# A change to a kernel

A Trainium2 kernel in raw Bass. Each change is traced through the code before it is run; then its result is given, and at the end why.

## The inputs

From the reference program:

~~~python
D_MODEL = 1024
BATCH = 1
SEQ = 256
DEPTH = 2
CHUNK = 64
N_A_LAYERS = DEPTH // 2
N_B_LAYERS = DEPTH - N_A_LAYERS
A_HEADS = 8
A_HEAD_K = 128
A_HEAD_V = 128
A_QK_WIDTH = A_HEADS * A_HEAD_K
A_V_WIDTH = A_HEADS * A_HEAD_V
A_CONV = 4
A_CONV_WIDTH = 2 * A_QK_WIDTH + A_V_WIDTH
A_IN_WIDTH = 2 * A_QK_WIDTH + 2 * A_V_WIDTH + 2 * A_HEADS
B_HEADS = 16
B_HEAD_DIM = 64
B_WIDTH = B_HEADS * B_HEAD_DIM
LEFT_CHUNKS = 8
BAND = (LEFT_CHUNKS + 1) * CHUNK
REL_CLIP = 256
FFN_DIM = 2816
FFN_CONV = 3
EPS = 1e-6
NEG_INF = -1e30
DEPTH_2 = 1
CTX_LEN = 256
GRID_W = 64
RET_HEADS = 4
RET_DK = 128
RET_DV = 128
RET_CHUNK = 128
RET_W = RET_HEADS * RET_DV
RET_SCALE = RET_DK ** -0.5
ATT_HEADS = 8
ATT_KV_HEADS = 2
ATT_GROUP = ATT_HEADS // ATT_KV_HEADS
ATT_HD = 64
ATT_W = ATT_HEADS * ATT_HD
ATT_SCALE = ATT_HD ** -0.5
Q_BLOCK = 128
MIX_W = RET_W + ATT_W
D_FF = 4 * D_MODEL
ROPE_BASE = 10000.0
RQ_OFF = 0
RK_OFF = RQ_OFF + RET_HEADS * RET_DK
RG_OFF = RV_OFF + RET_W
def setup_inputs(seed=0):
    out = dict(first_inputs(seed))
    for name, value in second_inputs(seed + 1).items():
        if name != "x":
            out[name + "_2"] = value
    return out
def setup_inputs(seed=0):
    import zlib
    import numpy as np
    out = dict(_drawn_inputs(seed))
    spreads = {}
    factors = {'a_out_norm': 4.377,
     'kv_norm': 8.0,
     'b_norm': 8.0,
     'b_rel_bias': 4.945,
     'f_norm': 2.922,
     'f_conv_b': 5.925,
     'final_norm': 2.784,
     'norm1_g_2': 8.0,
     'norm2_g_2': 8.0,
     'ret_gn_g_2': 8.0,
     'q_norm_g_2': 8.0,
     'k_norm_g_2': 8.0,
     'final_norm_g_2': 2.738}
    for name, (base, spread) in spreads.items():
        noise = np.random.default_rng([zlib.crc32(name.encode()), seed]).standard_normal(out[name].shape)
        drawn = base * np.exp(spread * noise) if base else spread * noise
        out[name] = jnp.asarray(drawn.astype(out[name].dtype))
    for name, factor in factors.items():
        out[name] = (out[name] * factor).astype(out[name].dtype)
    return out
~~~

## The kernel

This version passes the check below. Parts that the changes do not touch are left out, as marked.

~~~python
from contextlib import ExitStack, contextmanager
import numpy as np
import concourse.bass as bass
from concourse import mybir
F32 = mybir.dt.float32
F32R = mybir.dt.float32r
ALU = mybir.AluOpType
ACT = mybir.ActivationFunctionType
AX = mybir.AxisListType.X
P = 128
SEQ = 256
TT = SEQ // P
D = 1024
KD = D // P
EPS = 1e-6
NEG = -1e30
A_HEADS, HK = 8, 128
QKV_TILES = 3 * A_HEADS
A_TAPS = 4
B_HEADS, BH = 16, 64
FF = 2816
F_TILES = FF // P
F_TAPS = 3
# ... lines 24 to 26 left out
CTX = 256
LEVELS = 6
RAW = 4
SPLIT = 4
BLOCKS = {}
_n = 0
for _name, _count in (("qkv", 12), ("z", 4), ("wo_a", 4), ("up0", 22), ("down0", 11),
                      ("k", 4), ("v", 4), ("q", 4), ("wo_b", 4), ("up1", 22), ("down1", 11),
                      ("win", 11), ("wo_c", 4), ("ff1", 16), ("ff2", 16)):
    BLOCKS[_name] = (_n, _count)
# ... lines 37 to 40 left out
BANK = {}
_e = 0
for _name, (_b, _count) in BLOCKS.items():
    BANK[_name] = _e
    if _name in ("down0", "down1", "ff2"):
# ... lines 46 to 53 left out
COLS = {}
_c = 0
for _name, _count in (("a_norm", 8), ("kv_norm", 8), ("b_norm", 8), ("f_norm0", 8), ("f_norm1", 8),
                      ("norm1", 8), ("norm2", 8), ("a_conv", A_TAPS * 24), ("f_conv0", F_TAPS * 44),
                      ("f_conv1", F_TAPS * 44), ("f_bias0", 44), ("f_bias1", 44), ("b_mod", 48)):
    COLS[_name] = (_c, _count)
    _c += _count
N_COLS = _c
CONSTS = {}
_c = 0
for _name, _count in (("ident", P), ("ones", P), ("tri", P), ("low", P), ("upT", P), ("join", 7 * P), ("join1T", P)):
# ... lines 65 to 68 left out
_c = 0
for _name, _count in (("fwd", 512), ("bwd", 512), ("ge", 512), ("le", 512), ("pos", 8),
                      ("rcos", 128), ("rsin", 128), ("acos", 64), ("asin", 64)):
# ... lines 72 to 74 left out
STAGED = {}
_s = 0
for _name in ("qkv", "wo_a", "up0", "wo_b", "up1", "wo_c", "ff1"):
    STAGED[_name] = _s
    _s += BLOCKS[_name][1]
STAT = {n: i for i, n in enumerate(("a", "f0", "kv", "f1", "ctx", "x2", "n1", "n2", "fin"))}
TURN = {n: i for i, n in enumerate(("a", "f0", "kv", "f1", "ctx", "n1", "n2"))}
# ... lines 82 to 87 stand in the diff
AUX = 4
TOK_HEAD = [(f, t) for f0 in (16, 8, 0) for f in (f0, f0 + 4) for t in range(TT)]
TOK_BANK = [(6, ()), (7, (("pw", 1),)), (6, (("act", 1),)), (7, (("act", 2),)),
# ... lines 91 to 97 left out
        self.eng, self.sem, self.n, self.base = eng, sem, 0, 0
    def put(self, ins):
        ins.then_inc(self.sem, 1)
        self.n += 1
        return self.n
    def wait(self, n):
        self.eng.wait_ge(self.sem, self.base + n)
    def do(self, ins):
        self.wait(self.put(ins))
# ... lines 107 to 114 left out
def turns(eng, count, body, steps=None, each=0, between=None, before_last=None):
# ... lines 116 to 136 left out
def one(m):
    return bass.ds(m, 1)
def build(nc, a, out):
    with ExitStack() as ctx:
        def sb(name, shape, dt=F32, where=ctx):
            return where.enter_context(nc.sbuf_tensor(name, shape, dt))
        def sem(name):
            return ctx.enter_context(nc.semaphore(name))
# ... lines 145 to 148 left out
        xH = sb("xH", [P, KD, SEQ], F32R)
        xL = sb("xL", [P, KD, SEQ], F32R)
        cols = sb("cols", [P, N_COLS])
        cst = sb("cst", [P, N_CONSTS])
        rows_a = sb("rows_a", [P, 152])
        stage = sb("stage", [P, 2, 2, SEQ])
        cv = sb("cv", [P, 2, 2, SEQ])
        gate1 = sb("gate1", [P, D])
        gate2 = sb("gate2", [P, D])
        modc = sb("modc", [P, MOD_TILES, 2])
        gs1 = sb("gs1", [P, KD, 2])
        gs2 = sb("gs2", [P, KD])
        ssq = sb("ssq", [P, TT])
# ... lines 162 to 167 stand in the diff
            with ExitStack() as s:
                if kib:
                    sb(f"pad_{names[0][0]}", [P, kib * 256], where=s)
                return [sb(*n, where=s) for n in names]
        xn, xv, qk_t, rv, sg, aqkv, cakv = place(
            0, ("xn", [P, TT, D]), ("xv", [P, KD, SEQ]), ("qk_t", [P, TT, D]), ("rv", [P, TT, 512]), ("sg", [P, TT, 512]),
# ... lines 174 to 179 stand in the diff
            ("xcL", [P, KD, SEQ], F32R), ("xvc", [P, KD, SEQ]), ("wt", [P, 2, 512]), ("tb", [P, N_TABLES]),
            ("rows_c", [P, 640]))
# ... lines 182 to 198 left out
        with ExitStack() as s:
            tok = sb("tok", [P, TT, QKV_TILES, HK], where=s)
            feat = sb("feat", [P, QKV_TILES, SEQ], where=s)
            T_ = sb("T_", [P, 16, P], where=s)
# ... lines 203 to 213 left out
            aH = sb("aH", [P, SPLIT, SEQ], F32R, where=s)
            aL = sb("aL", [P, SPLIT, SEQ], F32R, where=s)
# ... lines 216 to 219 left out
            kT = sb("kT", [P, KD, SEQ], where=s)
            qT = sb("qT", [P, KD, SEQ], where=s)
            vt = sb("vt", [P, TT, D], where=s)
            x2H = sb("x2H", [P, KD, SEQ], F32R, where=s)
            x2L = sb("x2L", [P, KD, SEQ], F32R, where=s)
            slab = sb("slab", [P, B_HEADS, SEQ], where=s)
            st_b = sb("st_b", [P, 2, 3, 8], where=s)
        ps = [ctx.enter_context(nc.psum_tensor(f"ps{b}", [P, 512], F32)) for b in range(8)]
# ... lines 228 to 232 left out
        late_in = sem("late_in")
# ... lines 234 to 237 left out
        unit_done = sem("unit_done")
        bank_free = sem("bank_free")
        unstaged = sem("unstaged")
        silu_done = sem("silu_done")
        prod_done = sem("prod_done")
        a_hi = sem("a_hi")
        a_lo = sem("a_lo")
        sq_done = sem("sq_done")
        ms_done = sem("ms_done")
        rstd_done = sem("rstd_done")
        xn_done = sem("xn_done")
# ... lines 249 to 254 stand in the diff
        act_s = sem("act_s")
        dve_s = sem("dve_s")
# ... lines 257 to 264 left out
        gate_dve = sem("gate_dve")
        gate_pe = sem("gate_pe")
        gate_act = sem("gate_act")
# ... lines 268 to 332 left out
        def U(name):
            return 2 * BLOCKS[name][0]
        def halves(x, l, odd):
            s = 1 << l
            if odd is None:
# ... lines 338 to 343 stand in the diff
        def col(name, k, n=1):
            return cols[:, COLS[name][0] + k:COLS[name][0] + k + n]
# ... lines 346 to 354 left out
            def feature_major(name, w, at):
                wk = w.rearrange("(k p) n -> p k n", p=P)
                def body(i, j):
                    for f in range(2):
                        unit(i, 8, U(name) + 2 * j + f, wk[:, :, bass.ds(at(i * 4 + j, f), P)], KD)
                turns(sp, BLOCKS[name][1], body)
            def token_major(name, w, c0):
                wk = w.rearrange("(k p) n -> p k n", p=P)
                def body(i, j):
                    for g in range(2):
                        unit(i, 8, U(name) + 2 * j + g,
                             wk[:, 4 * g:4 * g + 4, bass.ds((i * 4 + j) * 256 + (c0(j) if callable(c0) else c0), 256)], 4)
                turns(sp, BLOCKS[name][1], body)
            def rows_of(name, w):
                wk = w.rearrange("(k p) n -> k p n", p=P)
                def body(i, j):
                    unit(i, 4, U(name) + j,
                         wk[one(i * 4 + j)].rearrange("a p n -> p (a n)"), 1)
# ... lines 373 to 396 left out
        def _(pe):
            mm = nc.tensor.matmul
            def three(o, l, r, first, last, check=False):
                mm(o, l[0], r[0], start=first, stop=False, skip_group_check=check)
                mm(o, l[0], r[1], start=False, stop=False, skip_group_check=check)
                return mm(o, l[1], r[0], start=False, stop=last, skip_group_check=check)
            def bank(name, i, j):
                e = BANK[name] + j
                if not (isinstance(i, int) and e < 4):
                    pe.wait_ge(bank_free, i * 4 + (e - 3))
                return ps[e % 4]
# ... lines 408 to 429 stand in the diff
                            for k in range(4):
                                last = three(b[:, t * 256:(t + 1) * 256],
# ... lines 432 to 434 left out
                    last.then_inc(unit_done, 1)
            def token_major(name, x, after=None):
                def body(i, j):
                    token_block([bank(name, i, j)], i, U(name) + 2 * j, [x])
                    if after:
# ... lines 440 to 452 stand in the diff
                    w = w_unit(i, 4, U(name) + j)
                    pe.wait_ge(a_lo, i * 4 + (ACTS[name] + j + 1))
                    first, last = isinstance(i, int) and j == 0, isinstance(i, int) and j == count - 1
                    for t in range(TT):
                        for c in range(2):
# ... lines 458 to 464 stand in the diff
                    for k in range(KD):
                        o = (k % 2) * SEQ + t * P
                        tr = nc.tensor.transpose(ps[AUX + k // 2][:, o:o + P], rows[:, t, k * P:(k + 1) * P], ident)
# ... lines 468 to 474 stand in the diff
                    for t in range(TT):
                        mm(ps[7][:, 8 * t:8 * t + 8], K_["tri"], sm[:, 10, 8 * t:8 * t + 8], start=True, stop=True)
                    mm(ps[7][:, 16:24], K_["ones"], sm[:, 10, 0:8], start=True, stop=True).then_inc(g_sum, 1)
# ... lines 478 to 673 left out
            def mix_pe():
# ... lines 675 to 717 left out
                for j in range(4):
# ... lines 719 to 730 left out
                    else:
                        pe.wait_ge(y_rows, 2)
                        pe.wait_ge(s_exp, 16)
                        for b in range(2):
                            for f in range(2):
                                for t in range(TT):
                                    o = f * SEQ + t * P
                                    tr = nc.tensor.transpose(ps[4 + b][:, o:o + P], o_r[:, t, 2 * b + f], ident)
# ... lines 739 to 742 left out
                    for s in range(2):
                        for k in range(4):
                            v = (cakv[:, k, P + 64 * s:P + 64 * s + 64] if k < 2
# ... lines 746 to 752 stand in the diff
            pe.wait_ge(c_ready, 1)
            for k in range(KD):
# ... lines 755 to 760 left out
            last.then_inc(ba_done, 1)
            feature_major("qkv", X)
# ... lines 763 to 773 stand in the diff
            feature_major("q", [x2H, x2L])
# ... lines 775 to 783 stand in the diff
            e = BANK["win"]
            for y, m in enumerate(WIN_ORDER):
                xs = [X, [xcH, xcL]] if m in CTX_BLOCKS else [X]
                pe.wait_ge(bank_free, e + len(xs) - 4)
# ... lines 788 to 801 left out
        def _(act):
            st = Steps(act, act_s)
            fn = nc.scalar.activation
            def hi(i, per, c):
                if isinstance(i, int) and c >= UNITS:
                    return
                act.wait_ge(unit_in[c % RAW], i * (16 * per // RAW) + 16 * (c // RAW + 1))
                if not (isinstance(i, int) and c < SPLIT):
                    act.wait_ge(unit_done, i * per + (c - SPLIT + 1))
                fn(wH[:, c % SPLIT], raw[:, c % RAW], ACT.Copy).then_inc(hi_done, 1)
            def ahead(i, c):
                hi(i, 8, c + SPLIT)
                hi(i, 8, c + SPLIT + 1)
            def blocks(name, evacuate, after=None):
                def body(i, j):
                    act.wait_ge(unit_done, i * 8 + (U(name) + 2 * j + 2))
                    evacuate(i, j, ps[(BANK[name] + j) % 4]).then_inc(bank_free, 1)
                    ahead(i, U(name) + 2 * j)
# ... lines 820 to 825 stand in the diff
                        act.wait_ge(unstaged, STAGED[name] + 3)
                        for t in range(TT):
                            fn(xn[:, t, 0:768], h[:, t, 0:768], ACT.Square, accum_out=ssq_part[:, t:t + 1])
                staging(name, before=before, after=after)
                act.wait_ge(unstaged, STAGED[name] + 4)
                for t in range(TT):
                    fn(xn[:, t, 768:], h[:, t, 768:], ACT.Square, accum_out=ssq[:, t:t + 1]).then_inc(sq_done, 1)
            def staging(name, func=ACT.Copy, after=None, between=None, before=None, before_last=None):
# ... lines 834 to 851 left out
            def first_tiles(name):
                def parts():
                    made(name, SPLIT - 1)
                    for m in range(SPLIT):
                        fn(aH[:, m], act_a[:, m], ACT.Copy).then_inc(a_hi, 1)
                return parts
            def down(name, count):
                def part(i, j):
                    m = j + SPLIT
                    act.wait_ge(unit_done, i * 4 + (U(name) + j + 1))
                    fn(aH[:, m % SPLIT], act_a[:, one(i * 4 + m)].rearrange("p a n -> p (a n)"),
                       ACT.Copy).then_inc(a_hi, 1)
                def body(i, j):
                    hi(i, 4, U(name) + j + SPLIT)
# ... lines 866 to 887 stand in the diff
                act.wait_ge(turned, 4 * TURN[turn] + 2)
                for k in range(4):
# ... lines 890 to 897 left out
            def cp(o, i, **kw):
                return fn(o, i, ACT.Copy, **kw)
# ... lines 900 to 1058 left out
            def silu_a(i, j):
                n = STAGED["qkv"] + j
                act.wait_ge(unstaged, i * 4 + (n + 1))
                fn(feat[:, bass.ds((i * 4 + j) * 2, 2)], cv[:, n % 2], ACT.Silu).then_inc(silu_done, 1)
# ... lines 1063 to 1106 stand in the diff
            for y, m in enumerate(WIN_ORDER):
                act.wait_ge(unit_done, U("win") + 2 * y + 2)
                b = ps[e % 4][:].rearrange("p (t n) -> p t n", t=TT)
# ... lines 1110 to 1143 left out
                    decay(y - 7)
            mix_act()
            projected("wo_c")
# ... lines 1147 to 1153 stand in the diff
                return nc.gpsimd.tensor_tensor(o, i, mhalf[:, 0:i.shape[1]], ALU.pow)
            nc.gpsimd.memset(mhalf[:], -0.5).then_inc(pool_s, 1)
            pool.wait_ge(pool_s, 1)
# ... lines 1157 to 1207 left out
        def _(dve):
# ... lines 1209 to 1214 left out
            def rep(x, n):
                return x.unsqueeze(1).broadcast_to([x.shape[0], n, x.shape[1]])
# ... lines 1217 to 1220 left out
            def lo(i, per, c):
                if isinstance(i, int) and c >= UNITS:
                    return
                dve.wait_ge(hi_done, i * per + (c + 1))
                rest(wL[:, c % SPLIT], raw[:, c % RAW], wH[:, c % SPLIT]).then_inc(lo_done, 1)
            def ahead(i, c):
                lo(i, 8, c + SPLIT)
                lo(i, 8, c + SPLIT + 1)
# ... lines 1229 to 1240 left out
            def blocks(name, before=None, each=0, before_last=None, after=None):
                def body(i, j):
                    if before:
                        before(i, j)
                    ahead(i, U(name) + 2 * j)
                    if after:
                        after(j)
                turns(dve, BLOCKS[name][1], body, st, each, before_last=before_last)
            def free(name, i, j):
# ... lines 1250 to 1256 stand in the diff
                for t in range(TT):
                    if o is None:
# ... lines 1259 to 1278 stand in the diff
                    if bias:
                        v = ts(xv[:, k], src, gain(k), bias(k), ALU.mult, ALU.add)
# ... lines 1281 to 1286 left out
            def first_tiles(name):
                def parts():
                    for m in range(SPLIT):
                        dve.wait_ge(a_hi, ACTS[name] + m + 1)
                        rest(aL[:, m], act_a[:, m], aH[:, m]).then_inc(a_lo, 1)
                return parts
            def down(name, count, gate=None):
                def body(i, j):
                    lo(i, 4, U(name) + j + SPLIT)
                    m = j + SPLIT
                    dve.wait_ge(a_hi, i * 4 + (ACTS[name] + m + 1))
                    rest(aL[:, m % SPLIT], act_a[:, one(i * 4 + m)].rearrange("p a n -> p (a n)"),
                         aH[:, m % SPLIT]).then_inc(a_lo, 1)
# ... lines 1300 to 1312 stand in the diff
                            tmp = stage[:, c].rearrange("p a b -> p (a b)")
                            st.do(tt(tmp, b, gate[:, c * 512:(c + 1) * 512], ALU.mult))
                            b = tmp
                        tt(hc, hc, b, ALU.add).then_inc(res_done, 1)
            def residual(name, gate=None, after=None):
                def body(i, j):
# ... lines 1319 to 1321 left out
                    hc = h[:, :, bass.ds((i * 4 + j) * 256, 256)]
                    if gate is not None:
# ... lines 1324 to 1329 stand in the diff
                nc.vector.tensor_copy(ba, ps[AUX + 1][:, 0:32].rearrange("p (t n) -> p t n", t=TT)).then_inc(g_dve, 1)
                dve.wait_ge(g_dve, 1)
# ... lines 1332 to 1667 left out
            def modulation():
# ... lines 1669 to 1671 left out
                for g in range(2):
                    tt(gate_diag[g].rearrange("p (a b) -> p a b", a=8), rep(ident, 8), bc(modc[:, 16 + 24 * g:24 + 24 * g, 0], P),
# ... lines 1674 to 1685 stand in the diff
                    for d in range(taps):
                        for f in range(2):
# ... lines 1688 to 1698 stand in the diff
                            if d == taps - 1 and f == 1:
                                c.then_inc(unstaged, 1)
# ... lines 1701 to 1746 stand in the diff
                    stt(h[:, t], h[:, t], rstd[:, t:t + 1], row[:], ALU.mult, ALU.mult).then_inc(res_done, 1)
                return o
            normed("x2", h, final(row_f1))
# ... lines 1750 to 1755 stand in the diff
                if y == 2:
                    dve.wait_ge(bank_free, BANK["win"] + 4)
# ... lines 1758 to 1791 left out
    parts = [np.eye(P), np.ones((P, P)), i <= j, np.where(j < i, 0.0, NEG), np.where(j >= i, 0.0, NEG), *joins, joins[0].T]
# ... lines 1793 to 1804 left out
    parts = [np.maximum(rel, 0), np.maximum(-rel, 0), rel >= 0, rel <= 0, pos + 1, SEQ - pos, CTX - 1 - pos, pos,
             rows(np.cos(ra)), rows(np.sin(ra)), rows(np.cos(aa)), rows(np.sin(aa))]
# ... lines 1807 to 1835 left out
~~~

## The check

Each version is built for the chip and then run in the instruction-level simulator with its race detector on. The run must end, and the outputs must be finite and agree with the reference within bounds. A version can fail by a data race, a semaphore race, a deadlock, NaN or inf, wrong values, a read of memory that it has not written, or a refusal by the build. The simulator fills memory that was never written with NaN and refuses most reads of bytes that still belong to an earlier tile.

## Change 1, to the kernel above

~~~diff
--- before.py
+++ after.py
@@ -82,6 +82,13 @@
 SCALED = {n: i for i, n in enumerate(("a", "f0", "kv", "q", "f1", "ctx", "n1", "n2"))}
 GAINED = {n: i for i, n in enumerate(("a", "f0", "kv", "q", "f1"))}
 SHIFTED = {n: i for i, n in enumerate(("ctx", "n1", "n2"))}
+READY = {}
+_c = 0
+for _name in SCALED:
+    READY[_name] = _c
+    _c += 4 if _name in GAINED else 2
+TAPS = {"up0": 0, "up1": 44}
+DOWN_TURN_BANKS = (4, 6, 5, 7)
 RES = {"down0": 4, "down1": 8, "x2": 10, "ff2": 14, "fin": 16}
 PRODS = {"down0": 0, "down1": 22}
 ACTS = {"down0": 0, "down1": 22, "ff2": 44}
@@ -162,6 +169,9 @@
         ssq_part = sb("ssq_part", [P, TT])
         msq = sb("msq", [P, TT])
         rstd = sb("rstd", [P, TT])
+        sqp = sb("sqp", [P, TT, 4])
+        rdiag = sb("rdiag", [P, SEQ])
+        rcol = sb("rcol", [P, SEQ])
         mhalf = sb("mhalf", [P, 32])
         lg = sb("lg", [P, 8])
         def place(kib, *names):
@@ -174,6 +184,8 @@
             ("aqkv", [P, TT, 768]), ("cakv", [P, TT, 256]))
         akT, dec, st_r, st_a, st_p = place(
             40, ("akT", [P, 512]), ("dec", [P, 4, TT, RET_H]), ("st_r", [P, 4, 8]), ("st_a", [P, TT, 2, 12]), ("st_p", [P, 3, 4]))
+        yL, = place(22, ("yL", [P, KD, SEQ], F32R))
+        yH, = place(48, ("yH", [P, KD, SEQ], F32R))
         row_f1, = place(44, ("row_f1", [P, D]))
         ctx_in, xcH, xcL, xvc, wt, tb, rows_c = place(
             56, ("ctx_in", [P, TT, D]), ("xcH", [P, KD, SEQ], F32R),
@@ -249,6 +261,11 @@
         turned = sem("turned")
         val_dve = sem("val_dve")
         x_bank = sem("x_bank")
+        r_dve = sem("r_dve")
+        r_pe = sem("r_pe")
+        r_done = sem("r_done")
+        tap_done = sem("tap_done")
+        half_done = sem("half_done")
         x_hi = sem("x_hi")
         x_ready = sem("x_ready")
         res_done = sem("res_done")
@@ -338,6 +355,7 @@
                 return x.rearrange("p (n s) -> p n s", s=s)
             return x.rearrange("p (n h s) -> p n h s", h=2, s=s)[:, :, odd]
         gate_diag = [cv[:].rearrange("p a b n -> p (a b n)"), xv[:, 0:4].rearrange("p a n -> p (a n)")]
+        r_order = ("up0", "k", "up1")
         block = ctx.enter_context(nc.Block())
         K_ = {n: cst[:, o:o + c] for n, (o, c) in CONSTS.items()}
         ident = K_["ident"]
@@ -408,22 +426,32 @@
             def w_unit(i, per, c):
                 pe.wait_ge(lo_done, i * per + (c + 1))
                 return [w[:, c % SPLIT] for w in (wH, wL)]
+            def row_scale(name):
+                e = r_order.index(name)
+                pe.wait_ge(bank_free, BANK[name])
+                pe.wait_ge(r_dve, 2 * e + 2)
+                mm(ps[(BANK[name] + 3) % 4][:, 0:SEQ], K_["ones"], rdiag[:], start=True, stop=True).then_inc(r_pe, 1)
             def feature_major(name, x, between=None, n=None):
                 def body(i, j):
+                    if name in r_order and j == 3:
+                        pe.wait_ge(r_done, r_order.index(name) + 1)
                     b = bank(name, i, j)
                     for f in range(2):
                         w = [y.rearrange("p (k n) -> p k n", k=KD) for y in w_unit(i, 8, U(name) + 2 * j + f)]
                         for k in range(KD):
-                            if n and isinstance(i, int) and j == 0 and f == 0 and k % 4 == 0:
-                                pe.wait_ge(x_ready, 2 * SCALED[n] + k // 4 + 1)
+                            s = 2 if n in GAINED else 4
+                            if n and isinstance(i, int) and j == 0 and f == 0 and k % s == 0:
+                                pe.wait_ge(x_ready, READY[n] + k // s + 1)
                             last = three(b[:, f * SEQ:(f + 1) * SEQ], [y[:, k] for y in w],
                                          [y[:, k] for y in x], k == 0, k == KD - 1)
                         last.then_inc(unit_done, 1)
+                    if name in r_order and isinstance(i, int) and j == 0:
+                        row_scale(name)
                 turns(pe, BLOCKS[name][1], body, between=between)
             def token_block(banks, i, c, xs, n=None):
                 for g in range(2):
                     if n:
-                        pe.wait_ge(x_ready, 2 * SCALED[n] + g + 1)
+                        pe.wait_ge(x_ready, READY[n] + g + 1)
                     w = [y.rearrange("p (k n) -> p k n", k=4) for y in w_unit(i, 8, c + g)]
                     for b, x in zip(banks, xs):
                         for t in range(TT):
@@ -440,13 +468,16 @@
                         after(j)
                 turns(pe, BLOCKS[name][1], body)
             def gate_rows(j):
-                if j not in (1, 2):
-                    return
-                pe.wait_ge(gate_dve, j)
-                for c in range(2):
-                    last = mm(ps[AUX + 2 * (j - 1) + c][:], K_["ones"], gate_diag[j - 1][:, c * 512:(c + 1) * 512],
-                              start=True, stop=True)
-                last.then_inc(gate_pe, 1)
+                if j == 0:
+                    for g in range(2):
+                        pe.wait_ge(gate_dve, g + 1)
+                        for c in range(2):
+                            last = mm(ps[AUX + 2 * g + c][:], K_["ones"], gate_diag[g][:, c * 512:(c + 1) * 512],
+                                      start=True, stop=True)
+                    last.then_inc(gate_pe, 1)
+                if j == 1:
+                    pe.wait_ge(gate_act, 1)
+                turn_added("wo_b", j)
             def down(name, count):
                 acc = [ps[AUX + 2 * t + c] for t in range(TT) for c in range(2)]
                 def body(i, j):
@@ -458,7 +489,28 @@
                             done = three(acc[2 * t + c][:], [y[:, j % SPLIT, t * P:(t + 1) * P] for y in (aH, aL)],
                                          [y[:, c * 512:(c + 1) * 512] for y in w], first, last, check=True)
                     done.then_inc(unit_done, 1)
-                turns(pe, count, body)
+                turns(pe, count - 2, body)
+                for c in range(2):
+                    for j in (count - 2, count - 1):
+                        w = w_unit(0, 4, U(name) + j)
+                        pe.wait_ge(a_lo, ACTS[name] + j + 1)
+                        for t in range(TT):
+                            done = three(acc[2 * t + c][:], [y[:, j % SPLIT, t * P:(t + 1) * P] for y in (aH, aL)],
+                                         [y[:, c * 512:(c + 1) * 512] for y in w], False, j == count - 1, check=True)
+                        if c == 1:
+                            done.then_inc(unit_done, 1)
+                    if c == 0:
+                        done.then_inc(half_done, 1)
+            def turn_pair(b, bank):
+                for k in (2 * b, 2 * b + 1):
+                    for t in range(TT):
+                        o = (k % 2) * SEQ + t * P
+                        tr = nc.tensor.transpose(ps[bank][:, o:o + P], h[:, t, k * P:(k + 1) * P], ident)
+                tr.then_inc(turned, 1)
+            def turn_added(name, j):
+                for b in {0: (), 1: (0,), 2: (1,), 3: (2, 3)}[j]:
+                    pe.wait_ge(unstaged, STAGED[name] + b + 1)
+                    turn_pair(b, AUX + b)
             def turn_rows(n, rows=xn):
                 for t in range(TT):
                     pe.wait_ge(xn_done, 2 * TURN[n] + t + 1)
@@ -468,7 +520,7 @@
                         if t == 1 and k % 2:
                             tr.then_inc(turned, 1)
             def ready(n):
-                pe.wait_ge(x_ready, 2 * SCALED[n] + 2)
+                pe.wait_ge(x_ready, READY[n] + (4 if n in GAINED else 2))
             def delta_front_pe():
                 def sums():
                     pe.wait_ge(g_dve, 4)
@@ -746,7 +798,7 @@
                                  else aqkv[:, k - 2, 640 + 64 * s:704 + 64 * s])
                             last = mm(ps[0][r:r + 64, s * SEQ:(s + 1) * SEQ], v, apT[:, s, k], start=k == 0, stop=k == 3)
                     last.then_inc(y_pe, 1)
-            X = [xH, xL]
+            X, Y = [xH, xL], [yH, yL]
             pe.wait_ge(consts_in, 48)
             turn_rows("a")
             ready("a")
@@ -763,11 +815,12 @@
             delta_front_pe()
             delta_pe()
             pe.wait_ge(y_ready, 4)
-            token_major("wo_a", X)
-            turn_rows("f0")
-            feature_major("up0", X, n="f0")
+            token_major("wo_a", X, lambda j: turn_added("wo_a", j))
+            feature_major("up0", Y, n="f0")
             down("down0", F_TILES)
-            turn_rows("kv")
+            for b in range(4):
+                pe.wait_ge(res_done, 2 * (b // 2) + 2)
+                turn_pair(b, DOWN_TURN_BANKS[b])
             feature_major("k", X, n="kv")
             token_major("v", X)
             ready("q")
@@ -775,9 +828,7 @@
             band_pe()
             pe.wait_ge(y_ready, 8)
             token_major("wo_b", X, gate_rows)
-            pe.wait_ge(gate_act, 2)
-            turn_rows("f1")
-            feature_major("up1", X, n="f1", between=lambda: turn_rows("ctx", ctx_in))
+            feature_major("up1", Y, n="f1", between=lambda: turn_rows("ctx", ctx_in))
             ready("ctx")
             down("down1", F_TILES)
             turn_rows("n1")
@@ -820,6 +871,35 @@
                     if after:
                         after(i, j)
                 turns(act, BLOCKS[name][1], body)
+            def turned_pair(n, turn, b, bank, gain, oH):
+                act.wait_ge(x_ready, READY[n])
+                act.wait_ge(turned, 4 * TURN[turn] + b + 1)
+                for k in (2 * b, 2 * b + 1):
+                    last = fn(oH[:, k], ps[bank][:, (k % 2) * SEQ:(k % 2 + 1) * SEQ], ACT.Identity, scale=gain(k))
+                last.then_inc(x_bank, 1)
+            def added(name, n, gain, after=None):
+                def part(j):
+                    act.wait_ge(unstaged, STAGED[name] + j + 1)
+                    for t in range(TT):
+                        q = fn(xn[:, t, j * 256:(j + 1) * 256], h[:, t, j * 256:(j + 1) * 256], ACT.Square,
+                               accum_out=sqp[:, t, j:j + 1])
+                        if j == 3:
+                            q.then_inc(sq_done, 1)
+                def pairs(i, j):
+                    if after:
+                        after(i, j)
+                    if j == 1:
+                        part(0)
+                    if j == 2:
+                        turned_pair(n, n, 0, AUX, gain, yH)
+                        part(1)
+                    if j == 3:
+                        turned_pair(n, n, 1, AUX + 1, gain, yH)
+                        part(2)
+                        for b in (2, 3):
+                            turned_pair(n, n, b, AUX + b, gain, yH)
+                        part(3)
+                staging(name, after=pairs)
             def projected(name, after=None):
                 def before(i, j):
                     if j == 3:
@@ -866,22 +946,21 @@
                     part(i, j)
                 made(name, count - 1)
                 turns(act, count - SPLIT, body)
-                for j in range(count - SPLIT, count):
+                for j in range(count - SPLIT, count - 2):
                     hi(0, 4, U(name) + j + SPLIT)
             def squares(n, src, other=xn, after=None):
                 for t in range(TT):
                     if after:
                         act.wait_ge(res_done, after(t))
                     fn(other[:, t], src[:, t], ACT.Square, accum_out=ssq[:, t:t + 1]).then_inc(sq_done, 1)
-            def scaled(n, turn, gain, bias, oH, xv=xv):
-                e = SCALED[n]
-                if e:
-                    act.wait_ge(x_ready, 2 * e)
+            def scaled(n, turn, gain, bias, oH, xv=xv, banks=(4, 5, 6, 7)):
+                if READY[n]:
+                    act.wait_ge(x_ready, READY[n])
                 if n in GAINED:
                     for b in range(4):
                         act.wait_ge(turned, 4 * TURN[turn] + b + 1)
                         for k in (2 * b, 2 * b + 1):
-                            last = fn(oH[:, k], ps[AUX + b][:, (k % 2) * SEQ:(k % 2 + 1) * SEQ], ACT.Identity, scale=gain(k))
+                            last = fn(oH[:, k], ps[banks[b]][:, (k % 2) * SEQ:(k % 2 + 1) * SEQ], ACT.Identity, scale=gain(k))
                         last.then_inc(x_bank, 1)
                     return
                 e = SHIFTED[n]
@@ -1063,44 +1142,72 @@
             staging("qkv", after=silu_a)
             delta_front_act()
             delta_act()
-            projected("wo_a")
-            def silu_f(which):
-                def after(i, j):
-                    n = STAGED[which] + j
-                    act.wait_ge(unstaged, i * 4 + (n + 1))
-                    fn(cv[:, n % 2, 0], cv[:, n % 2, 0], ACT.Silu).then_inc(silu_done, 1)
-                return after
+            added("wo_a", "f0", lambda k: col("f_norm0", k))
             def ffn(l):
-                n = f"f{l}"
+                up, down_ = f"up{l}", f"down{l}"
                 if l == 1:
                     act.wait_ge(late_in, 64)
-                    act.wait_ge(ms_done, STAT["f1"] + 1)
                     squares("ctx", ctx_in, xvc[:].rearrange("p (t k) n -> p t (k n)", t=TT))
-                scaled(n, n, lambda k: col(f"f_norm{l}", k), no, xH)
-                staging(f"up{l}", after=silu_f(f"up{l}"), before_last=first_tiles(f"down{l}"), between=None if l == 0 else lambda: scaled(
+                wname, si = f"f_conv{l}", 12 + 22 * l
+                def silu(i, j):
+                    act.wait_ge(unstaged, i * 4 + (STAGED[up] + j + 1))
+                    o = cv[:, (STAGED[up] + j) % 2, 0]
+                    fn(o, o, ACT.Silu).then_inc(silu_done, 1)
+                def body(i, j):
+                    ahead(i, U(up) + 2 * j)
+                    n, m = STAGED[up] + j, i * 4 + j
+                    act.wait_ge(bank_free, i * 4 + (BANK[up] + j + 1))
+                    if not (isinstance(i, int) and j < 2):
+                        act.wait_ge(prod_done, i * 4 + (PRODS[down_] + j - 1))
+                    for f in range(2):
+                        c = m + f * F_TILES
+                        fn(cv[:, n % 2, f], stage[:, n % 2, f], ACT.Identity,
+                           scale=cols[:, one(COLS[wname][0] + (F_TAPS - 1) * 2 * F_TILES + c)],
+                           bias=cols[:, one(COLS[f"f_bias{l}"][0] + c)]).then_inc(tap_done, 1)
+                    if not (isinstance(i, int) and j == 0):
+                        silu(i, j - 1)
+                turns(act, BLOCKS[up][1], body, before_last=first_tiles(down_), between=None if l == 0 else lambda: scaled(
                     "ctx", "ctx", lambda k: gs1[:, k, 1:2], lambda k: modc[:, k, 1:2], xcH, xvc))
-                down(f"down{l}", F_TILES)
+                silu(0, F_TILES - 1)
+                down(down_, F_TILES)
             ffn(0)
-            squares("kv", h, after=lambda t: RES["down0"] - 2 + 2 * t)
-            scaled("kv", "kv", lambda k: col("kv_norm", k), no, xH)
-            scaled("q", "kv", lambda k: col("b_norm", k), no, x2H)
-            def two(buf, scale=1.0):
-                return lambda i, j, b: fn(buf[:, bass.ds((i * 4 + j) * 2, 2)], b[:].rearrange("p (f n) -> p f n", f=2),
-                                          ACT.Copy, scale=scale)
-            blocks("k", two(kT))
-            blocks("v", lambda i, j, b: fn(vt[:, :, bass.ds((i * 4 + j) * 256, 256)],
-                                           b[:].rearrange("p (t n) -> p t n", t=TT), ACT.Copy))
-            blocks("q", two(qT, BH ** -0.5))
+            def part(c):
+                for t in range(TT):
+                    act.wait_ge(res_done, RES["down0"] - 4 + 2 * c + t + 1)
+                    q = fn(xn[:, t, c * 512:(c + 1) * 512], h[:, t, c * 512:(c + 1) * 512], ACT.Square,
+                           accum_out=sqp[:, t, c:c + 1])
+                    if c == 1:
+                        q.then_inc(sq_done, 1)
+            part(0)
+            scaled("kv", "kv", lambda k: col("kv_norm", k), no, xH, banks=DOWN_TURN_BANKS)
+            part(1)
+            for j in (2, 3):
+                hi(0, 4, U("k") + j)
+            scaled("q", "kv", lambda k: col("b_norm", k), no, x2H, banks=DOWN_TURN_BANKS)
+            for j in range(4):
+                ahead(0, U("k") + 2 * j)
+            act.wait_ge(rstd_done, STAT["kv"] + 1)
+            act.wait_ge(bank_free, BANK["v"])
+            def v_rows(i, j, b):
+                for t in range(TT):
+                    last = fn(vt[:, t, j * 256:(j + 1) * 256], b[:, t * 256:(t + 1) * 256], ACT.Identity, scale=rstd[:, t:t + 1])
+                return last
+            blocks("v", v_rows)
+            for j in range(4):
+                ahead(0, U("q") + 2 * j)
             band_act()
             def gates_placed(i, j):
-                if j in (1, 2):
-                    act.wait_ge(gate_pe, j)
-                    for c in range(2):
-                        last = cp((gate1, gate2)[j - 1][:, c * 512:(c + 1) * 512], ps[AUX + 2 * (j - 1) + c][:])
+                if j == 0:
+                    act.wait_ge(gate_pe, 1)
+                    for g, o in enumerate((gate1, gate2)):
+                        for c in range(2):
+                            last = cp(o[:, c * 512:(c + 1) * 512], ps[AUX + 2 * g + c][:])
                     last.then_inc(gate_act, 1)
-            projected("wo_b", gates_placed)
+            added("wo_b", "f1", lambda k: col("f_norm1", k), gates_placed)
             ffn(1)
-            squares("x2", h, after=lambda t: RES["down1"] - 2 + 2 * t)
+            squares("x2", h, after=lambda t: RES["down1"] - 1 + t)
+            for j in (2, 3):
+                hi(0, 4, U("win") + j)
             squares("n1", h, after=lambda t: RES["x2"] - 1 + t)
             scaled("n1", "n1", lambda k: gs1[:, k, 0:1], lambda k: modc[:, k, 0:1], xH)
             e = BANK["win"]
@@ -1147,7 +1254,7 @@
             scaled("n2", "n2", lambda k: gs2[:, k:k + 1], lambda k: modc[:, 24 + k, 0:1], xH)
             staging("ff1", func=ACT.Relu, before_last=first_tiles("ff2"))
             down("ff2", FF2_TILES)
-            squares("fin", h, after=lambda t: RES["ff2"] - 2 + 2 * t)
+            squares("fin", h, after=lambda t: RES["ff2"] - 1 + t)
         @block.gpsimd
         def _(pool):
             def inverse_root(o, i):
@@ -1250,7 +1357,7 @@
                 dve.wait_ge(bank_free, i * 4 + (BANK[name] + j + 1))
             def normed(n, src, o=None):
                 dve.wait_ge(sq_done, 2 * STAT[n] + 2)
-                if n in ("f0", "f1", "n2"):
+                if n == "n2":
                     st.do(tt(ssq[:], ssq[:], ssq_part[:], ALU.add))
                 ts(msq[:], ssq[:], 1.0 / D, EPS, ALU.mult, ALU.add).then_inc(ms_done, 1)
                 dve.wait_ge(rstd_done, STAT[n] + 1)
@@ -1259,20 +1366,19 @@
                         ts(xn[:, t], src[:, t], rstd[:, t:t + 1], None, ALU.mult).then_inc(xn_done, 1)
                     else:
                         o(t)
-            def scaled(n, turn, gain, bias, oH, oL, xv=xv):
-                e = SCALED[n]
+            def turned_pair(n, b, bank, gain, oH, oL):
+                dve.wait_ge(x_bank, 4 * GAINED[n] + b + 1)
+                for k in (2 * b, 2 * b + 1):
+                    last = stt(oL[:, k], ps[bank][:, (k % 2) * SEQ:(k % 2 + 1) * SEQ], gain(k),
+                               oH[:, k].bitcast(F32), ALU.mult, ALU.subtract)
+                last.then_inc(x_ready, 1)
+            def scaled(n, turn, gain, bias, oH, oL, xv=xv, banks=(4, 5, 6, 7)):
                 if n in GAINED:
                     for b in range(4):
-                        dve.wait_ge(x_bank, 4 * GAINED[n] + b + 1)
-                        for k in (2 * b, 2 * b + 1):
-                            last = stt(oL[:, k], ps[AUX + b][:, (k % 2) * SEQ:(k % 2 + 1) * SEQ], gain(k),
-                                       oH[:, k].bitcast(F32), ALU.mult, ALU.subtract)
-                        if b % 2:
-                            last.then_inc(x_ready, 1)
+                        turned_pair(n, b, banks[b], gain, oH, oL)
                     return
                 dve.wait_ge(turned, 4 * TURN[turn] + 4)
-                if e:
-                    dve.wait_ge(x_ready, 2 * e)
+                dve.wait_ge(x_ready, READY[n])
                 e = SHIFTED[n]
                 for k in range(4, 8):
                     src = ps[AUX + k // 2][:, (k % 2) * SEQ:(k % 2 + 1) * SEQ]
@@ -1300,13 +1406,16 @@
                     if name == "down0" and isinstance(i, int):
                         mod_sums(1)
                 turns(dve, count - SPLIT, body)
-                for j in range(count - SPLIT, count):
+                for j in range(count - SPLIT, count - 2):
                     lo(0, 4, U(name) + j + SPLIT)
                     if name == "down0":
-                        mod_sums(1)
-                dve.wait_ge(unit_done, U(name) + count)
-                for t in range(TT):
-                    for c in range(2):
+                        mod_sums(2)
+                for c in range(2):
+                    if c == 0:
+                        dve.wait_ge(half_done, ("down0", "down1", "ff2").index(name) + 1)
+                    else:
+                        dve.wait_ge(unit_done, U(name) + count)
+                    for t in range(TT):
                         hc = h[:, t, c * 512:(c + 1) * 512]
                         b = ps[AUX + 2 * t + c][:]
                         if gate is not None:
@@ -1324,6 +1433,24 @@
                         st.do(tt(s, s, rep(gate[:, bass.ds((i * 4 + j) * 256, 256)], TT), ALU.mult))
                     tt(hc, hc, s, ALU.add).then_inc(unstaged, 1)
                 blocks(name, body, 1 if gate is not None else 0, after=after)
+            def added(name, n, gain, after=None):
+                def pairs(j):
+                    for b in {0: (), 1: (), 2: (0,), 3: (1, 2, 3)}[j]:
+                        turned_pair(n, b, AUX + b, gain, yH, yL)
+                    if after:
+                        after(j)
+                residual(name, after=pairs)
+            def row_scale(n, name, parts):
+                dve.wait_ge(sq_done, 2 * STAT[n] + 2)
+                st.do(nc.vector.tensor_reduce(ssq[:], sqp[:, :, 0:parts], AX, ALU.add))
+                ts(msq[:], ssq[:], 1.0 / D, EPS, ALU.mult, ALU.add).then_inc(ms_done, 1)
+                dve.wait_ge(rstd_done, STAT[n] + 1)
+                for t in range(TT):
+                    ts(rdiag[:, t * P:(t + 1) * P], ident, rstd[:, t:t + 1], None, ALU.mult).then_inc(r_dve, 1)
+                e = r_order.index(name)
+                dve.wait_ge(r_pe, e + 1)
+                nc.vector.tensor_copy(rcol[:], ps[(BANK[name] + 3) % 4][:, 0:SEQ]).then_inc(r_done, 1)
+                dve.wait_ge(r_done, e + 1)
             def gates():
                 ba = sm[:, 12:14, 0:16]
                 v = lambda k: sm[:, k, 0:16].rearrange("p (t n) -> p t n", t=TT)
@@ -1674,12 +1801,12 @@
                        ALU.mult).then_inc(gate_dve, 1)
                 st.put(stt(gs1[:], modc[:, 8:16], 1.0, bc(col("norm1", 0, 8), 2), ALU.add, ALU.mult))
                 st.put(stt(gs2[:], modc[:, 32:40, 0], 1.0, col("norm2", 0, 8), ALU.add, ALU.mult))
-            def conv(name, taps, tiles, bias, nextto):
-                wname = {"qkv": "a_conv", "up0": "f_conv0", "up1": "f_conv1"}[name]
+            def conv(name, taps, tiles, nextto):
+                wname = "a_conv"
                 def body(i, j):
                     free(name, i, j)
                     n = STAGED[name] + j
-                    if name == "qkv" and not (isinstance(i, int) and j < 2):
+                    if not (isinstance(i, int) and j < 2):
                         dve.wait_ge(silu_done, i * 4 + (j - 1))
                     m = i * 4 + j
                     marks = [0, 0]
@@ -1688,11 +1815,7 @@
                             o, x = cv[:, n % 2, f], stage[:, n % 2, f]
                             w = cols[:, one(COLS[wname][0] + (taps - 1 - d) * tiles + nextto(m, f))]
                             if d == 0:
-                                if bias:
-                                    c = ts(o, x, w, cols[:, one(COLS[bias][0] + nextto(m, f))], ALU.mult, ALU.add)
-                                else:
-                                    c = ts(o, x, w, None, ALU.mult)
-                                marks[f] = st.put(c)
+                                marks[f] = st.put(ts(o, x, w, None, ALU.mult))
                                 continue
                             st.wait(marks[f])
                             c = stt(o[:, d:], x[:, 0:SEQ - d], w, o[:, d:], ALU.mult, ALU.add)
@@ -1701,46 +1824,74 @@
                             else:
                                 marks[f] = st.put(c)
                 return body, 2 * taps - 1
-            body, each = conv("qkv", A_TAPS, QKV_TILES, None, lambda m, f: m * 2 + f)
+            body, each = conv("qkv", A_TAPS, QKV_TILES, lambda m, f: m * 2 + f)
             blocks("qkv", body, each)
             delta_front()
             delta()
             mod_sums(4)
-            residual("wo_a", after=lambda j: mod_sums(2 if j < 3 else 1))
-            def ffn(l, before):
-                dve.wait_ge(unstaged, before)
-                normed(f"f{l}", h)
-                if l == 1:
-                    dve.wait_ge(xn_done, 2 * TURN["f1"] + 2)
-                    normed("ctx", ctx_in, lambda t: ts(ctx_in[:, t], ctx_in[:, t], rstd[:, t:t + 1], None,
-                                                       ALU.mult).then_inc(xn_done, 1))
-                scaled(f"f{l}", f"f{l}", lambda k: col(f"f_norm{l}", k), None, xH, xL)
-                up = f"up{l}"
-                conv_, steps = conv(up, F_TAPS, 2 * F_TILES, f"f_bias{l}", lambda m, f: m + f * F_TILES)
-                si = 12 + 22 * l
-                def body(i, j):
-                    conv_(i, j)
-                    ahead(i, U(up) + 2 * j)
+            added("wo_a", "f0", lambda k: col("f_norm0", k), after=lambda j: mod_sums(2 if j < 3 else 1))
+            def ffn(l):
+                up, wname, si = f"up{l}", f"f_conv{l}", 12 + 22 * l
+                row_scale(f"f{l}", up, 4)
+                def product(i, j):
                     n = STAGED[up] + j
                     dve.wait_ge(silu_done, i * 4 + (si + j + 1))
                     tt(act_a[:, one(i * 4 + j)].rearrange("p a n -> p (a n)"), cv[:, n % 2, 0], cv[:, n % 2, 1],
                        ALU.mult).then_inc(prod_done, 1)
-                turns(dve, BLOCKS[up][1], body, st, steps, before_last=first_tiles(f"down{l}"), between=None if l == 0 else lambda: scaled(
+                def body(i, j):
+                    n, m = STAGED[up] + j, i * 4 + j
+                    dve.wait_ge(unit_done, i * 8 + (U(up) + 2 * j + 2))
+                    tt(stage[:, n % 2], ps[(BANK[up] + j) % 4][:].rearrange("p (f n) -> p f n", f=2), rep(rcol[:], 2),
+                       ALU.mult).then_inc(bank_free, 1)
+                    ahead(i, U(up) + 2 * j)
+                    dve.wait_ge(bank_free, i * 4 + (BANK[up] + j + 1))
+                    marks = [0, 0]
+                    for d in range(1, F_TAPS):
+                        for f in range(2):
+                            o, x = cv[:, n % 2, f], stage[:, n % 2, f]
+                            w = cols[:, one(COLS[wname][0] + (F_TAPS - 1 - d) * 2 * F_TILES + m + f * F_TILES)]
+                            if d == 1:
+                                dve.wait_ge(tap_done, i * 8 + (TAPS[up] + 2 * j + f + 1))
+                            else:
+                                st.wait(marks[f])
+                            c = stt(o[:, d:], x[:, 0:SEQ - d], w, o[:, d:], ALU.mult, ALU.add)
+                            if d == F_TAPS - 1 and f == 1:
+                                c.then_inc(unstaged, 1)
+                            else:
+                                marks[f] = st.put(c)
+                    if not (isinstance(i, int) and j == 0):
+                        product(i, j - 1)
+                    elif l == 1:
+                        normed("ctx", ctx_in, lambda t: ts(ctx_in[:, t], ctx_in[:, t], rstd[:, t:t + 1], None,
+                                                           ALU.mult).then_inc(xn_done, 1))
+                turns(dve, BLOCKS[up][1], body, st, 2 * F_TAPS - 3, before_last=first_tiles(f"down{l}"), between=None if l == 0 else lambda: scaled(
                     "ctx", "ctx", lambda k: gs1[:, k, 1:2], lambda k: modc[:, k, 1:2], xcH, xcL, xvc))
+                product(0, F_TILES - 1)
                 down(f"down{l}", F_TILES)
-            ffn(0, STAGED["wo_a"] + 4)
-            dve.wait_ge(res_done, RES["down0"])
-            normed("kv", h)
-            scaled("kv", "kv", lambda k: col("kv_norm", k), None, xH, xL)
-            scaled("q", "kv", lambda k: col("b_norm", k), None, x2H, x2L)
-            blocks("k", after=lambda j: mod_sums(1))
+            ffn(0)
+            scaled("kv", "kv", lambda k: col("kv_norm", k), None, xH, xL, banks=DOWN_TURN_BANKS)
+            for j in (2, 3):
+                lo(0, 4, U("k") + j)
+            scaled("q", "kv", lambda k: col("b_norm", k), None, x2H, x2L, banks=DOWN_TURN_BANKS)
+            row_scale("kv", "k", 2)
+            def key_tiles(i, j):
+                dve.wait_ge(unit_done, U("k") + 2 * j + 2)
+                tt(kT[:, 2 * j:2 * j + 2], ps[(BANK["k"] + j) % 4][:].rearrange("p (f n) -> p f n", f=2), rep(rcol[:], 2),
+                   ALU.mult).then_inc(bank_free, 1)
+            def query_tiles(i, j):
+                dve.wait_ge(unit_done, U("q") + 2 * j + 2)
+                if j == 0:
+                    dve.wait_ge(bank_free, BANK["q"])
+                stt(qT[:, 2 * j:2 * j + 2], ps[(BANK["q"] + j) % 4][:].rearrange("p (f n) -> p f n", f=2), BH ** -0.5,
+                    rep(rcol[:], 2), ALU.mult, ALU.mult).then_inc(bank_free, 1)
+            blocks("k", key_tiles, after=lambda j: mod_sums(1))
             blocks("v", after=lambda j: mod_sums(1))
-            blocks("q", after=lambda j: mod_sums(2 if j else 1))
+            blocks("q", query_tiles, after=lambda j: mod_sums(2 if j else 1))
             mod_sums(1)
             band()
             modulation()
-            residual("wo_b")
-            ffn(1, STAGED["wo_b"] + 4)
+            added("wo_b", "f1", lambda k: col("f_norm1", k))
+            ffn(1)
             dve.wait_ge(res_done, RES["down1"])
             def final(row):
                 def o(t):
@@ -1750,6 +1901,8 @@
             dve.wait_ge(res_done, RES["x2"])
             normed("n1", h)
             scaled("n1", "n1", lambda k: gs1[:, k, 0:1], lambda k: modc[:, k, 0:1], xH, xL)
+            for j in (2, 3):
+                lo(0, 4, U("win") + j)
             for y in range(len(WIN_ORDER)):
                 if y < 10:
                     ahead(0, U("win") + 2 * y)
~~~

### Trace

1. The diff, in order.
- Tables: `READY` counts 4 increments of `x_ready` per GAINED stage and 2 per SHIFTED one; `TAPS`, `DOWN_TURN_BANKS = (4, 6, 5, 7)`.
- SBUF: `sqp`, `rdiag`, `rcol` (about 2 KiB per partition); `yL` placed at 22 KiB, `yH` at 48 KiB, 8 KiB each.
- Semaphores: `r_dve`, `r_pe`, `r_done`, `tap_done`, `half_done`.
- PE: `row_scale`, finer `x_ready` waits, gate rows at j==0, `turn_added`, `down` split by column half, `turn_pair`.
- ACT: `turned_pair`, `added`, `down` without its last two `hi`, `ffn` with the last tap on ACT, `v_rows`, explicit `ahead` calls.
- DVE: `turned_pair`, `down` halves, `added`, `row_scale`, new conv body, `key_tiles`, `query_tiles`.

2. `READY`: a=0, f0=4, kv=8, q=12, f1=16, ctx=20, n1=22, n2=24. `turned_pair` on DVE increments once per pair, so four per GAINED stage. SHIFTED stages need two, and DVE gives both. `4 * GAINED[n] + b + 1` matches four `x_bank` increments. These counts agree.

3. Does `token_block` with `n` still wait enough? It waits `READY[n] + g + 1`, g up to 1. For a SHIFTED n that is complete; for a GAINED one it would cover only pairs 0 and 1. The visible `token_major` passes no n, and "win" uses n1, which is SHIFTED. In `feature_major`, s=2 for GAINED gives four waits k//2+1 up to 4; for n=None the wait is skipped by `if n`. `ready("q")` waits 16. Closed.

4. Banks at `down`'s end. `turns(pe, count - 2, body)` with count 22 gives 20 trips, then j=20, 21 for c=0 and again for c=1. Weight slots: units U+20 and U+21 are re-read for c=1, while `unit_done` increments only then, so neither wH slot is recycled. `start=first` is False in the tail and true only at i int, j==0. Does `body`'s `last` (j == count-1) matter? It is never true in 20 trips, and the tail supplies stop. ff2 has 32 units: 30 trips. PE's `turns` may roll 20 trips into loops of four (i*4+j), 20=5×4; 30 leaves two, which its unseen lines must handle, as 22 did before.

5. The dropped `hi`/`lo` for the last two units. ACT's loop `range(count - SPLIT, count - 2)` covers j=18, 19 and stages units U+22, U+23, the next stage's first two. U+24 and U+25 must come later. After down0: `for j in (2, 3): hi(0, 4, U("k") + j)` stages U("k")+2, +3, where U("k")=U("down0")+22. Matches. After down1: `U("win") + j`, matches; ff2 ends the stream. But hi at per 4 versus 8 with i=0 ignores per. `hi` for U("k")+2 waits `unit_done >= c-SPLIT+1` = U("down0")+21, satisfied by the tail's c==1. DVE places `lo` for the same units after the first `scaled`. Order of hi remains sequential: 22, 23, then 24, 25, then `ahead(0, U("k")+0)` gives +4, +5. Good.

6. ACT `ahead(0, U("k") + 2j)` issues k+4..k+11, then waits `rstd_done` and `bank_free >= BANK["v"]`. `blocks("v")` calls `ahead` from U("v"). k has 8 units, so ahead reaches k+4..k+11 = v+0..v+3; v's then v+4.. on. DVE `blocks("k", key_tiles)` runs `before` then `ahead`. Can ACT stall on `unit_done` for k+0..7? PE runs k with lo from DVE. DVE, before its `blocks("k")`, sits in `row_scale("kv","k",2)`, waiting on `sq_done`, from ACT part(1), issued before; `rstd_done` from Pool; then `r_pe`. PE issues `row_scale` after block j=0, which uses units k+0, k+1, whose lo was done in `down`. `pe.wait_ge(bank_free, BANK["k"])`: all earlier blocks evacuated. `r_dve >= 2e+2`: DVE makes it. So no cycle here.

7. Bank for `row_scale`: `ps[(BANK[name]+3) % 4]`, the bank of block j=3, guarded by `r_done` before j=3. Blocks j=1, 2 use other banks, and `bank_free >= BANK` covers its previous user. In `bank()`, j=3 also waits `bank_free >= e-3`, i.e. block e-4. For up0, ones × rdiag: K=128, out[p, s]=sum rdiag[k, s] = rstd of that column. Right. The fp32 matmul is [128x128]×[128x256], legal.

8. up0 with the row scale deferred: DVE `row_scale("f0", up, 4)` waits `sq_done >= 2*STAT+2`. STAT a=0, f0=1, so 4. `added` increments twice at j==3: total 4. ACT's part(3) waits `unstaged >= STAGED["wo_a"]+4`. Fine. Semantics: y = h·gain unnormalised, scaled by rstd per column at evacuation; bias is added in ACT's last tap after scaling. Right.

9. `added` order for wo_a. PE `token_major` calls `turn_added` after block j: j=1 turns pair 0, needs `unstaged >= STAGED+1`. DVE `residual` body j then `ahead`, then after(j). At j=2, DVE waits `x_bank` pair 0, which needs ACT `turned_pair` 0 in ACT's j=2 and PE's turn after its block 1. At j=3, DVE needs pairs 1, 2, 3: PE turns 1 after block 2, and 2, 3 after block 3 (needs `unstaged` +3, +4; DVE's body(3) comes first). ACT j=3: pair 1, part(2), pairs 2, 3. Is PE block 3 starved? Its units were staged in `ahead` at j=1. Closed.

10. Bank use in wo_b: `gate_rows` j=0 writes banks 4..7; j=1 waits `gate_act >= 1` before turning pair 0 into bank 4. ACT copies gates in `pairs` at j==0. DVE's `modulation()` precedes `added("wo_b")` and feeds `gate_dve` 1, 2. `gate_diag` lives in `cv` and `xv[:, 0:4]`; the new conv next writes `cv` in up1, after.

11. New conv: ACT writes `cv` after `bank_free >= BANK+j+1`, so stage is written; for j>=2 it waits `prod_done >= PRODS + j - 1`, that is, product j-2 done. DVE's product(j-2) occurs in its body j-1, before body j. DVE writes `stage[n%2]` in body j; its last ACT reader is tap j-2. DVE body j-2 waited `tap_done` for both f. Good. ACT for j=0, 1 has no `prod_done` wait: the previous cv users are DVE's `mod_sums` (up0) or gate_diag read by PE (up1), fenced by `gate_act` on ACT. For up0, cv's last users were DVE's `mod_sums` products; ACT's write is ordered after them by its `bank_free` wait, which a later DVE instruction meets.

12. `tap_done` counts: up0 two per trip, 22 trips = 44, so TAPS up1=44. DVE wait `i*8 + TAPS + 2j+f+1` agrees. `silu` waits `unstaged >= STAGED+j+1`, one per trip. `before_last=first_tiles`: ACT `made(name, 3)` waits `prod_done` for tile 3; fine. Steps each=`2*F_TAPS-3`=3: d=1 puts two, d=2 f=0 puts one; total 3. Good. Normed "ctx" inside body 0, at l==1, uses `ts` without st, so the count holds.

13. ctx ordering: DVE's `normed("ctx")` rewrites `msq`, `rstd` after `row_scale("f1")` finished reading rstd through `r_done`. STAT ctx=4, f1=3: ACT squares("ctx") issue after part(3). `ssq` is written by ACT squares("ctx") as accum while DVE's `tensor_reduce(ssq...)` for f1 and its `msq` read may be in flight. The old code had `act.wait_ge(ms_done, STAT["f1"] + 1)` before those squares, and the diff removes it.

14. Does anything else order them? ACT: part(3) increments `sq_done` to 8, `turns` ends, then `act.wait_ge(late_in, 64)` (a DMA count), then squares("ctx") writes `ssq[:, 0:1]`. DVE: `sq_done >= 8`, then reduce writes `ssq`, then `ts(msq, ssq)` reads it. ACT waits for nothing from DVE after part(3)'s own wait for `unstaged` +4, which DVE raises before its pairs 2, 3. In `pairs` part(3) is last, and the only later work is `staging`'s own unseen tail, if any (`ahead` inside the visible `blocks` comes before `after`). `staging` lines 834–851 are left out; its evacuation comes before `after`. So a write of `ssq` by ACT races with DVE's write and read, unless hidden lines intervene.

15. Could `sq_done` itself misfire? DVE waits 8; ACT's ctx squares raise it to 10, both from ACT in order, so the wait is sound. The ssq conflict is unaffected: ACT's ctx square runs right after part(3), beside DVE's reduce.

16. kv and x2: `squares("x2")` writes `ssq` after `res_done` of down1, long after. After kv, the next ssq writer is f1 by DVE. So only ctx meets this.

17. `yL` at 22–30 KiB and `yH` at 48–56 KiB alias other tiles; `xn` covers 0–8, `xv` 8–16, `qk_t` 16–24, `rv` 24–28, `sg` 28–32. qk_t and rv are written in win, after up1. `row_f1` at 44–48 ends where yH begins, and `ctx_in` starts at 56. The aliases with the delta and band tiles cannot be formed from the printed lines.

18. The strongest finding is the removed `ms_done` wait: ACT's ctx accumulator into `ssq` against DVE's f1 reduce and mean, ordered by no printed line. The forecast is a race report on `ssq` in layer 1, with a hidden alias of `yL` or `yH` as the lesser doubt.

Verdict before the run: it fails with a data race (chance of passing: 16 in 100).

### Result

The version failed with a data race.

~~~text
RaceCondition: Single-core race (core 0)
WRITE(ssq) without proper synchronization with prior op WRITE(ssq) which is Activation instruction #431, but this WRITE is only synchronized with Activation instructions through #430.
Prior Instruction I-7327 : ACT Activation wait:S[late_in]>=64 out=[dt.float32@xvc_set:[[2048, 128], [1, 1024]], dt.float32@ssq_set:[[2, 128], [1, 1]]] in=[dt.float32@ctx_in_set:[[2048, 128], [1, 1024]], 0, 1, 0] func=ActivationFunctionType.Square  update:S[sq_done]++1
Current Instruction I-10116 : DVE TensorReduce wait:S[sq_done]>=8 out=[dt.float32@ssq_set:[[2, 128], [1, 2]]] in=[dt.float32@sqp_set:[[8, 128], [4, 2], [1, 4]]] op=AluOpType.add axis=AxisListType.X  update:S[dve_s]++1
~~~

## Trying a fix

Steps 13 and 14 found it: ACT #431, I-7327, is the unfenced `squares("ctx")` write; DVE I-10116 is the f1 reduce. Restore `ms_done >= 4`. Another stale order is mended: `xn_done` now counts only a, ctx, n1, n2, while `turn_rows("ctx")` awaits 9 and 10.

~~~diff
--- before.py
+++ after.py
@@ -514,5 +514,5 @@
             def turn_rows(n, rows=xn):
                 for t in range(TT):
-                    pe.wait_ge(xn_done, 2 * TURN[n] + t + 1)
+                    pe.wait_ge(xn_done, 2 * ("a", "ctx", "n1", "n2").index(n) + t + 1)
                     for k in range(KD):
                         o = (k % 2) * SEQ + t * P
@@ -1148,4 +1148,5 @@
                 if l == 1:
                     act.wait_ge(late_in, 64)
+                    act.wait_ge(ms_done, STAT["f1"] + 1)
                     squares("ctx", ctx_in, xvc[:].rearrange("p (t k) n -> p t (k n)", t=TT))
                 wname, si = f"f_conv{l}", 12 + 22 * l
~~~

`ms_done` reaches 4 after DVE has read the f1 `ssq`, and needs only ACT work issued earlier, so the wait closes the race without a cycle. The recounted `xn_done` waits become 1-2, 3-4, 5-6 and 7-8, matching the remaining `normed` calls; `turned` still counts four per stage. Left-out `xn_done` waits, the place of `between` in `turns`, or another fault after layer 1 could still fail the run. Chance of passing: 72 in 100.

The patched version failed with a data race.

~~~text
RaceCondition: Single-core race (core 0)
WRITE(stage) without proper synchronization with prior op READ(stage) which is DVE instruction #1438, but this WRITE is only synchronized with DVE instructions through #1437.
Prior Instruction I-11299 : DVE TensorTensor wait:S[dve_s]>=407 out=[dt.float32@h_set:[[2048, 128], [1, 512]]] in=[dt.float32@h_set:[[2048, 128], [1, 512]], dt.float32@stage_set:[[1024, 128], [1, 512]]] op=AluOpType.add  update:S[res_done]++1
Current Instruction I-11300 : DVE TensorTensor out=[dt.float32@stage_set:[[1024, 128], [1, 512]]] in=[dt.float32@ps6_set:[[512, 128], [1, 512]], dt.float32@gate2_set:[[1024, 128], [1, 512]]] op=AluOpType.mult  update:S[dve_s]++1
~~~

### A second try, on top of the first

The `ssq` race is gone and a later fault shows: the run now reaches `down` of `ff2`, the use with `gate2`. The change turned its final loops to `c` outside, `t` inside, but left `tmp = stage[:, c]`. I-11299, DVE #1438, adds `stage` for t=0 and counts only `res_done`; the next instruction, I-11300, multiplies `ps6` (c=0, t=1) into the same slot, synchronized only through #1437. In the old order slots alternated, and the `st.do` of the other slot's product stood between the read and the reuse. Indexing `stage` by `t` restores that: before c=1, t=0 rewrites slot 0, the completed wait on the c=0, t=1 product follows the slot's earlier add. The other gated use, `residual`, kept its order.

~~~diff
--- before.py
+++ after.py
@@ -1421,5 +1421,5 @@
                         b = ps[AUX + 2 * t + c][:]
                         if gate is not None:
-                            tmp = stage[:, c].rearrange("p a b -> p (a b)")
+                            tmp = stage[:, t].rearrange("p a b -> p (a b)")
                             st.do(tt(tmp, b, gate[:, c * 512:(c + 1) * 512], ALU.mult))
                             b = tmp
~~~

The slots run 0, 1, 0, 1 again, and each reuse follows a `st.do` wait placed after the slot's last read. `tmp` keeps its 512 columns, the gate slice still follows `c`, and no count changes. Only the `fin` stage remains after this point; its `res_done` waits of 13 and 14 match the new order of adds. Wrong values at the final comparison are the remaining doubt. Chance of passing: 88 in 100.

The patched version passed the check.

The run confirms the patch as a whole in the check (it was not run on a chip), and it cures both races. The restored `ms_done` wait gives up the overlap of the ctx squares with the f1 sums. No run tested the `xn_done` recount alone. "needs only ACT work issued earlier" leaves out PE, whose `wo_b` blocks and transposes must also come first.

## Why change 1 failed

A wait covers only what came before the increment that it met, so DVE's wait on `sq_done` did not cover ACT's next square. Before the change, `act.wait_ge(ms_done, STAT["f1"] + 1)` held that square back.

The `stage` scratch falls under a second rule: the check lets such a slot be rewritten only after a wait or an explicit drain that covers its last read, even on one engine. With `c` inside, the other slot's `st.do` supplied that wait. Both instructions of that race are DVE's own, in program order, and no run tells whether a chip would meet it.

The Trainium skill's architecture page says engines run in parallel and synchronize only through semaphores, so a chip is exposed to the `ssq` race too: the reduce could overwrite a ctx sum, or the accumulator could replace an f1 sum before `ts` reads it. How often the timing allows this was not run.

The trace in hindsight. The forecast was right, and steps 13 and 14 decided it.

The result settles step 14's doubt over the left-out part of `staging`: nothing there ordered the pair. Step 4's rolling of `turns` was a guess, and step 17's alias question stayed open on left-out lines.

Step 11 names the wrong semaphore: ACT raises `gate_act`, and what holds ACT's writes of `cv` behind PE's read of `gate_diag` is its wait on `gate_pe`. Step 6 equates k+4..k+11 with v+0..v+3, but only k+8..k+11 are units of v. Step 13 counts `rstd` among the writes of `normed`, which itself writes `msq` and waits on `rstd_done`. None of the three touches the forecast.

The trace missed two later faults. Step 13 took up the ctx stage without counting `xn_done`: `turn_rows("ctx", ctx_in)` waits for 9, yet by then only `normed("a")` and the ctx rows can have raised it, to 4, so PE would wait there for ever (no run kept the old count past this point). Step 4 followed the weight slots through the new column halves of `down` but not the scratch `stage[:, c]`, which the new loop order reuses at once; the first patched run met that race. The patched version mends both.

To carry over. When a change drops a semaphore wait, list the accesses that the wait held back and find what still orders each of them after the reads and writes it must follow. When it drops increments, recount every remaining wait on that semaphore. When it swaps two loops, recheck which index picks each scratch slot.
